# A change to a kernel

A Trainium2 kernel in raw Bass. Each change is traced through the code before it is run; then its result is given, and at the end why.

## The inputs

From the reference program:

~~~python
D_MODEL = 1024
BATCH = 1
SEQ = 512
DEPTH = 1
GRID_W = 64
CTX_LEN = 256
MIX_WIDTH = D_MODEL
HG_WIDTH = MIX_WIDTH // 2
HG_HEADS = 4
HG_KDIM = 128
HG_KEYS = HG_HEADS * HG_KDIM
HG_VDIM = HG_WIDTH // HG_HEADS
SC_WIDTH = MIX_WIDTH - HG_WIDTH
CONV_W = 3
CHUNK = 32
N_EXPERTS = 16
EC_CAPACITY = 2
EXPERT_DFF = 2 * D_MODEL
N_MOD = 6
EPS = 1e-6
IN_COLS = 3 * HG_KEYS + 2 * HG_WIDTH + 3 * SC_WIDTH
PLE_DIM = 256
NSA_HEADS = 8
NSA_GROUPS = 2
NSA_HPG = NSA_HEADS // NSA_GROUPS
HEAD_DIM = 64
CMP_LEN = 32
CMP_STRIDE = 16
CMP_HIDDEN = 256
SEL_LEN = 64
SEL_TOP = 16
WINDOW = 512
Q_BLOCK = 128
FORCE_SCORE = 1e4
CONV_CH = 512
CONV_WIDTH = 31
D_FF = 2816
FFN_CONV_WIDTH = 3
NEG = -1e30
NSA_Q = NSA_HEADS * HEAD_DIM
NSA_KV = 3 * 2 * NSA_GROUPS * HEAD_DIM
NSA_GATE = 3 * NSA_HEADS
CONV_IN = 2 * CONV_CH
MERGE = 2 * D_MODEL
N_IN = NSA_Q + NSA_KV + NSA_GATE + CONV_IN + MERGE
_drawn_inputs = setup_inputs
def setup_inputs(seed=0):
    out = dict(first_inputs(seed))
    for name, value in second_inputs(seed + 1).items():
        if name != "x":
            out[name + "_2"] = value
    return out
def setup_inputs(seed=0):
    import zlib
    import numpy as np
    out = dict(_drawn_inputs(seed))
    spreads = {}
    factors = {'ctx': 7.592,
     'c_ctx': 8.0,
     'norm_mix': 4.583,
     'norm_ffn': 7.118,
     'hg_norm': 8.0,
     'g_mix_2': 2.791,
     'cmp_pos_k_2': 24.063,
     'cmp_pos_v_2': 22.939,
     'conv_b_2': 4.027,
     'conv_ln_g_2': 2.899,
     'conv_ln_b_2': 8.0,
     'b_conv_out_2': 4.956,
     'ffn_conv_b_2': 4.112,
     'g_ple_2': 27.463}
    for name, (base, spread) in spreads.items():
        noise = np.random.default_rng([zlib.crc32(name.encode()), seed]).standard_normal(out[name].shape)
        drawn = base * np.exp(spread * noise) if base else spread * noise
        out[name] = jnp.asarray(drawn.astype(out[name].dtype))
    for name, factor in factors.items():
        out[name] = (out[name] * factor).astype(out[name].dtype)
    return out
~~~

## The kernel

This version passes the check below. Parts that the changes do not touch are left out, as marked.

~~~python
from contextlib import ExitStack
import concourse.bass as bass
from concourse import mybir
F32 = mybir.dt.float32
F32R = mybir.dt.float32r
I32 = mybir.dt.int32
ALU = mybir.AluOpType
ACT = mybir.ActivationFunctionType
AX = mybir.AxisListType
P = 128
T = 512
D = 1024
# ... lines 13 to 17 left out
SEMS = (
# ... lines 19 to 23 left out
    "a_mix", "v_mix", "xt", "sq", "sqs", "wsq", "a_route", "v_route", "pe_back", "xt_back", "v_gather", "a_up", "v_up", "hT", "ys",
# ... lines 25 to 33 left out
def build_program(nc, I, out):
    ctx = ExitStack()
    with ctx:
        s = {n: ctx.enter_context(nc.semaphore("s_" + n)) for n in DMA_SEMS + SEMS}
        at, bank_of, count = {}, {}, {}
        def up(ins, name, *key):
            ins.then_inc(s[name], 1)
            count[name] = at[(name, *key)] = at[name] = count.get(name, 0) + 1
        def so_far(name):
            return count.get(name, 0)
        def val(name, *key):
            return at.get((name, *key) if key else name, 1) if counting else at[(name, *key) if key else name]
# ... lines 46 to 53 left out
        ctx.enter_context(nc.sbuf_tensor("gap", [P, 16], F32))
        low, high = lay("low", 0, M, F32), lay("high", M, NW - M, F32)
        banks = [ctx.enter_context(nc.psum_tensor(f"bank{i}", [P, 512], F32)) for i in range(8)]
# ... lines 57 to 130 left out
        osb, osq = gE, v3(mem(2048, M + 2048), 4)
# ... lines 132 to 175 left out
        last, ssq, red = small[:, 118:122], small[:, 122:138], small[:, 138:142]
# ... lines 177 to 303 left out
        ZF, VI, ZB, QC, GC, GATEC, VC_, GATEB, WO = range(9)
# ... lines 305 to 347 left out
        def v_divide(v, c, pieces=range(4)):
            for i in pieces:
                z = quarter(c, i)
                v.wait_ge(s["hi"], val("hi", c, i))
                up(v.tensor_tensor(low_part(c)[:, z], whole(c)[:, z], high_part(c)[:, z].bitcast(F32), ALU.subtract),
                   "lo_v", c, i)
# ... lines 354 to 369 left out
        def sync(sp):
# ... lines 371 to 430 left out
            for n in (0, 1, 2, 15, *range(3, 15), *range(16, NBLK)):
# ... lines 432 to 440 left out
                if n == 15:
                    sp.wait_ge(s["v_mix"], val("v_mix", "on", 3))
# ... lines 443 to 504 left out
        def freed(c):
            fixed = {ZF: ("pe_proj", "cgate", 0, 1), VI: ("pe_proj", "vctx", 1), ZB: ("pe_proj", "sigb", 3),
                     QC: ("pe_proj", "q", 3), GC: ("pe_proj", "gtok", 3), GATEC: ("pe_fill", "c", 3),
# ... lines 508 to 520 left out
        def tensor(pe):
            turn = {"order": list(range(8)), "i": 0}
            free, ready = {}, set()
            def after(b):
                if b in free:
                    pe.wait_ge(s[free[b][0]], val(*free[b]))
            def take(key, *reader):
# ... lines 528 to 530 left out
                free[b], bank_of[key] = reader, b
                return banks[b]
            def claim(b, key, *reader):
                after(b)
                free[b], bank_of[key] = reader, b
                return banks[b]
# ... lines 537 to 668 left out
                    o = take(("cf", t, half), "a_proj", "cf", t, half)
                    up(turn_blocks(o, [ctok[:, t, 512 * half + 128 * j:512 * half + 128 * j + 128] for j in range(4)]),
                       "pe_proj", "cf", t, half)
            pe.wait_ge(s["rows"], 16 * len(rows1))
            o = take(("pt2",), "v_pre", "pt2")
            up(turn_blocks(o, [stage[:, i, :] for i in range(1, 5)]), "pe_pre", "pt2")
            turn["order"], turn["i"] = [4, 5, 6, 7], 0
            for t in range(4):
                o = take(("vtok", t), "a_proj", "vtok", t)
                up(project_tokens(o, VI, t, UH, UL), "pe_proj", "vtok", t)
                if t == 1:
                    ctx_gate(ZF, 0)
            for t in range(2):
                o = take(("vctx", t), "a_proj", "vctx", t)
                up(project_tokens(o, VI, t, HCH, HCL), "pe_proj", "vctx", t)
            ctx_state(0)
            ctx_gate(ZB, 1)
            for h in range(4):
                o = take(("sigb", h), "a_proj", "sigb", h)
                up(project(o[:, :], ZB, h, UH, UL), "pe_proj", "sigb", h)
            ctx_state(1)
            for h in range(4):
                o = take(("q", h), "a_proj", "q", h)
                up(project(o[:, :], QC, h, UH, UL), "pe_proj", "q", h)
            for t in range(4):
                o = take(("gtok", t), "a_proj", "gtok", t)
                up(project_tokens(o, GC, t, UH, UL), "pe_proj", "gtok", t)
            def ada_rows():
                pe.wait_ge(s["consts"], val("consts", "ones256"))
                pe.wait_ge(s["acc"], val("acc", 31))
                for b in range(2):
                    o = claim(b, ("adaR", b), "adaR", b)
                    part = acc[:, 2048 * b:2048 * b + 2048].rearrange("p (j g m) -> p g j m", j=4, g=4)
                    for g in range(4):
                        ins = pe.matmul(v3(o[32 * g:32 * g + 32, :], 4), ones256[:, 0:32], part[:, g], start=True, stop=True)
                    up(ins, "pe_ada", "rows", b)
            def ada_rest():
                o = claim(3, ("adaR",), "adaT", "rest")
                for b in range(2):
                    pe.wait_ge(s["adaR"], val("adaR", b))
                    for j in range(4):
                        n = 32 * b + 8 * j
                        ins = pe.matmul(o[:, n:n + 8].rearrange("p (g r) -> p g r", r=2), adarows[b][:, 128 * j:128 * j + 128],
                                        ident[:, 0:P:32].unsqueeze(2).to_broadcast([P, 4, 2]), start=True, stop=True)
                up(ins, "pe_ada", "rest")
            def conv(which, j):
                c, reader = VC_, ("v_fill", "u", j)
                o = take(("cv", which, j), *reader)
                up(project(o[:, :], c, j, UH, UL), "pe_fill", which, j)
            def conv_half(which, j, half):
                c, reader = (GATEB, ("v_fill", "yb", j)) if which == "b" else (GATEC, ("a_fill", "c", j))
                if half == 0:
                    claim(6, ("cv", which, j), *reader)
                ins = project(banks[6][:, :], c, j, UH, UL, ks=range(4 * half, 4 * half + 4))
                if half:
                    up(ins, "pe_fill", which, j)
            def gla(d):
                K = gK[d]
                pe.wait_ge(s["v_gla"], val("v_gla", "gates", d))
                for t in range(4):
                    o = take(("kt", d, t), "a_gla" if t % 2 else "v_gla", "kt", d, t)
                    up(turn_blocks(o, [K[:, h, 128 * t:128 * t + 128] for h in range(4)]), "pe_gla", "kt", d, t)
                if d == 0:
                    ada_rest()
                def scored(t):
                    o = take(("sc", d, t), "v_gla", "sc", d, t)
                    z = slice(128 * t, 128 * t + 128)
                    for h in range(4):
                        ins = pe.matmul(o[:, 128 * h:128 * h + 128], gE[:, h, z], gD[:, h, z], start=True, stop=True)
                    up(ins, "pe_scores", d, t)
                scored(0)
                for t in range(4):
                    if t < 3:
# ... lines 742 to 748 stand in the diff
                                        vtok[:, t, 128 * h:128 * h + 128], start=d == 0 and h == 0, stop=False,
                                        skip_group_check=True)
                    up(ins, "pe_gla", "o", d, t)
                def scan_products(i):
                    os_ = [(n_, take(("kv", d, n_), "state", d, n_)) for n_ in (i, i + 1) if n_ < 15]
                    if i == 0:
                        pe.wait_ge(s["v_gla"], val("v_gla", "kt", d, 2))
                        pe.wait_ge(s["a_gla"], val("a_gla", "kt", d, 3))
                    for h in range(4):
                        for n_, o in os_:
                            t, c = divmod(15 - n_ if d else n_, 4)
                            pp = slice(32 * c, 32 * c + 32)
                            ins = pe.matmul(o[:, 128 * h:128 * h + 128], gB[pp, t, 128 * h:128 * h + 128],
                                            vtok[pp, t, 128 * h:128 * h + 128], start=True, stop=True)
                    up(ins, "pe_scan", d, i)
                def from_states(q):
                    pe.wait_ge(s["state"], val("state", d, 4 * q + 2))
                    if q == 0:
                        pe.wait_ge(s["v_proj"], val("v_proj", "s0", d))
                    for h in range(4):
                        for i in range(4 * q, 4 * q + 4):
                            n = 15 - i if d else i
                            t, c = divmod(n, 4)
                            prev = Sring[:, (i - 1) % 7, h, :] if i else S0[:, d, h, :]
                            ins = pe.matmul(banks[t][32 * c:32 * c + 32, 128 * h:128 * h + 128],
                                            gD[:, h, 32 * n:32 * n + 32], prev, start=False, stop=False,
                                            skip_group_check=True)
                    up(ins, "pe_inter", d, q)
                turn["order"], turn["i"] = [4, 5, 7], 0
                for i in range(8):
                    scan_products(2 * i)
                    conv_half("b" if d else "c", i // 2, i % 2)
                    if i in (2, 4, 6, 7):
                        from_states((i - 1) // 2)
                turn["order"], turn["i"] = [4, 5, 6, 7], 0
            ada_rows()
            gla(0)
            for j in range(4):
                conv("v", j)
            gla(1)
            mixh = [MH[:, k, :] for k in range(4)] + YH
            mixl = [ML[:, k, :] for k in range(4)] + [YL[:, k, :] for k in range(4)]
            def wout(c, os_, js, ks, first, last_, *ready_key):
                wh, wl = tiles(c, 8)
                for k in ks:
                    weights(c, k, 8)
                    if k >= 4:
                        pe.wait_ge(s["g_y"], val("g_y", k - 4))
                    else:
                        pe.wait_ge(s["v_mix"], val("v_mix", "ml", 3))
                    for o, j in zip(os_, js):
                        z = slice(128 * j, 128 * j + 128)
                        ins = three(o[:, :], wh[:, k, z], wl[:, k, z], mixh[k], mixl[k], k == first, k == last_)
                return ins
            def square_sum(g, *reader):
                o = take(("st", g), *reader)
                pe.wait_ge(s["sqs"], val("sqs", g, 7))
                up(pe.matmul(o[:, :], onesD, SUMMED[g], start=True, stop=True), "pe_sq", g, 7, 0)
            res = [take(("res", j), "xt", "res", j) for j in range(4)]
            wout(WO, res, range(4), range(4, 8), 4, 3)
            turn["order"] = [0, 1, 2, 3]
            for t in range(4):
                o = take(("mix", t), "v_mix", "ml", t)
                pe.wait_ge(s["v_mix"], val("v_mix", "on", t))
                up(turn_blocks(o, [osb[:, t, 128 * h:128 * h + 128] for h in range(4)]), "pe_mix", "o", t)
            for t in range(4):
                pe.wait_ge(s[f"x{t // 2}"], 32)
                for half in range(2):
                    o = take(("xr", t, half), "a_mix", "xr", t, half)
                    up(turn_blocks(o, [xres[:, t, 512 * half + 128 * j:512 * half + 128 * j + 128] for j in range(4)]),
                       "pe_mix", "xr", t, half)
            for j in range(4):
                up(wout(WO, [res[j]], [j], range(4), 4, 3), "pe_mix", "res", j)
# ... lines 822 to 856 left out
            def keep_busy(n):
                for _ in range(n):
                    pe.matmul(banks[spare][:, 0:256], ident, ones256, start=True, stop=True)
            def token_rows(t, half, js=range(4)):
                if js[0] == 0:
                    take(("h2", t, half), "a_route", "h2", t, half)
                o = banks[bank_of["h2", t, half]]
# ... lines 864 to 927 left out
            def expert_up(p, kind, k, *between):
# ... lines 929 to 933 left out
                for r in range(2):
                    pe.wait_ge(s["v_gather"], val("v_gather", "xs", p, 2 * k + r))
                    for fc in range(4):
                        o = banks[4 * kind + fc]
# ... lines 938 to 1184 left out
            def compressed_values(i):
# ... lines 1186 to 1188 left out
                for g in range(2):
                    ins = pe.matmul(banks[i % 2][64 * g:64 * g + 64, :], VC[32 * i:32 * i + 32, g, :],
# ... lines 1191 to 1193 left out
            def values(un):
                i, br = un // 2, un % 2
                Tb, ob = PTr[un % 2], (un // 2) % 2
                if br == 0:
                    after(ob)
                    free[ob] = ("ol", i)
                elif i:
                    compressed_values(i)
                for kt in range(4):
                    n = min(kt, 2)
                    reader = "turned_v" if n == 1 else "turned_a"
                    for g in range(2):
                        pe.wait_ge(s[reader], val(reader, un, g, n))
                        ins = pe.matmul(banks[ob][64 * g:64 * g + 64, 128 * kt:512], VS[:, br, kt, 64 * g:64 * g + 64],
# ... lines 1208 to 1324 left out
        def scalar(a):
            def bank(*key):
                return banks[bank_of[key]] if key in bank_of else banks[0]
# ... lines 1328 to 1336 left out
            def square(g, d, ready_key, which=0, gain=1.0):
# ... lines 1338 to 1343 left out
                up(a.activation(bufs[k % 2], XT[:, d, :], ACT.Square, scale=gain), "sq", g, d, which)
# ... lines 1345 to 1352 left out
            for i in range(4):
                if i % 2 == 0:
                    a.wait_ge(s[f"x{i // 2}"], 16)
                up(a.activation(xn[:, i, :], xtok[:, i, :], ACT.Square, accum_out=ss[:, i:i + 1]), "a_pre", "sqx", i)
# ... lines 1357 to 1381 left out
            for i in range(2):
                if i:
                    a.wait_ge(s["a_pre"], val("a_pre", "sqc", 0))
                up(a.activation(xn[:, 3, :], ctok[:, i, :], ACT.Square, accum_out=ss[:, 4 + i:5 + i]), "a_pre", "sqc", i)
# ... lines 1386 to 1420 left out
                if d:
                    a.wait_ge(s["pe_scores"], val("pe_scores", 0, 3))
                    a.wait_ge(s["state"], val("state", 0, 14))
                a.activation(dec, gB.rearrange("p h (n c) -> p h n c", c=32)[:, :, :, 0 if d else 31], ACT.Exp)
                up(a.activation(gE, gB, ACT.Exp, scale=-1.0), "a_gla", "e", d)
                if d:
                    a.wait_ge(s["pe_inter"], val("pe_inter", 0, 3))
                up(a.activation(gD, gB, ACT.Exp), "a_gla", "d", d)
            def tokens(d):
                for t in (1, 3):
                    a.wait_ge(s["pe_gla"], val("pe_gla", "kt", d, t))
                    up(copy(gB[:, t, :], bank("kt", d, t)[:, :]), "a_gla", "kt", d, t)
            a.wait_ge(s["pe_proj"], val("pe_proj", "zf"))
            for h in range(4):
                up(a.activation(gA[:, h, :], bank("sig", h)[:, :], ACT.Sigmoid), "a_proj", "sig", h)
            for t in range(2):
                for half in range(2):
                    a.wait_ge(s["pe_proj"], val("pe_proj", "cf", t, half))
                    up(copy(CF[:, 4 * half:4 * half + 4, 128 * t:128 * t + 128], v3(bank("cf", t, half)[:, :], 4)),
                       "a_proj", "cf", t, half)
            a.wait_ge(s["v_proj"], val("v_proj", "hcm"))
            up(copy(HCH, CF), "a_proj", "hch")
            for t in range(4):
                a.wait_ge(s["pe_proj"], val("pe_proj", "vtok", t))
                up(copy(vtok[:, t, :], bank("vtok", t)[:, :]), "a_proj", "vtok", t)
                if t == 1:
                    ctx_gate(0)
            a_divide(a, ZB)
            for t in range(2):
                a.wait_ge(s["pe_proj"], val("pe_proj", "vctx", t))
                up(copy(vctx[:, t, :], bank("vctx", t)[:, :]), "a_proj", "vctx", t)
            ctx_gate(1)
            for h in range(4):
                a.wait_ge(s["pe_proj"], val("pe_proj", "sigb", h))
                a.wait_ge(s["acc"], val("acc", 21))
                up(a.activation(U[:, h, :], bank("sigb", h)[:, :], ACT.Sigmoid), "a_proj", "sigb", h)
                if h == 0:
                    a_divide(a, QC)
            for h in range(4):
                a.wait_ge(s["pe_proj"], val("pe_proj", "q", h))
                up(copy(qT[:, h, :], bank("q", h)[:, :]), "a_proj", "q", h)
                if h == 1:
                    a_divide(a, GC)
            gates(0)
            for t in range(4):
                a.wait_ge(s["pe_proj"], val("pe_proj", "gtok", t))
                up(a.activation(gtok[:, t, :], bank("gtok", t)[:, :], ACT.Silu), "a_proj", "gtok", t)
                if t == 1:
                    a_divide(a, GATEC)
            for b in range(2):
                a.wait_ge(s["pe_ada"], val("pe_ada", "rows", b))
                up(copy(adarows[b], bank("adaR", b)[:, :]), "adaR", b)
            tokens(0)
            for j in range(4):
                a.wait_ge(s["pe_fill"], val("pe_fill", "c", j))
                up(copy(u[:, j, :], bank("cv", "c", j)[:, :]), "a_fill", "c", j)
                if j < 2:
                    a_divide(a, VC_, [2 * j, 2 * j + 1])
            gates(1)
            a_divide(a, GATEB)
            for j in range(2):
                a.wait_ge(s["v_fill"], val("v_fill", "u", j))
                up(a.activation(ymix[:, j, :], u[:, j, :], ACT.Copy, scale=col["conv_w"][:, 4 + j:5 + j]), "a_fill", "y0", j)
            tokens(1)
            for j in range(2, 4):
                a.wait_ge(s["v_fill"], val("v_fill", "u", j))
                up(a.activation(ymix[:, j, :], u[:, j, :], ACT.Copy, scale=col["conv_w"][:, 4 + j:5 + j]), "a_fill", "y0", j)
            for j in range(4):
                a.wait_ge(s["v_fill"], val("v_fill", "yb", j))
                if j < 3:
                    a.wait_ge(s["v_fill"], val("v_fill", "y2", j + 1))
                up(copy(YH[j], ymix[:, j, :]), "a_fill", "yh", j)
                if j < 2:
# ... lines 1494 to 1505 stand in the diff
                z = slice(128 * t, 128 * t + 128)
                a.wait_ge(s["pe_mix"], val("pe_mix", "o", t))
                up(copy(MH[:, :, z], v3(bank("mix", t)[:, :], 4)), "a_mix", "mh", t)
            for t in range(4):
                for half in range(2):
                    a.wait_ge(s["pe_mix"], val("pe_mix", "xr", t, half))
                    up(copy(XT[:, 4 * half:4 * half + 4, 128 * t:128 * t + 128], v3(bank("xr", t, half)[:, :], 4)),
                       "a_mix", "xr", t, half)
            a_divide(a, WO + 1)
            for d in range(8):
                square(1, d, ("res", d))
            a.activation(small[:, 592:593], epst, ACT.Sqrt)
            a.wait_ge(s["pe_route"], val("pe_route", "aff"))
            up(a.activation(roott, v3(bank("aff")[:, 0:256], 4)[:, :, 32], ACT.Sqrt, bias=epst), "a_route", "root")
            a.activation(small[:, 593:594], epst, ACT.Exp)
            a.wait_ge(s["v_route"], val("v_route", "affs"))
            up(a.activation(flat(aff), flat(aff), ACT.Exp), "a_route", "affe")
            for t in range(4):
                for half in range(2):
                    a.wait_ge(s["pe_route"], val("pe_route", "h2", t, half))
                    up(a.activation(H2[:, t, 512 * half:512 * half + 512], bank("h2", t, half)[:, :], ACT.Copy,
                                    scale=rtok[:, t:t + 1]), "a_route", "h2", t, half)
            def ple_kept(n):
                t, h = divmod(n, 2)
                a.wait_ge(s["pe_ple"], val("pe_ple", "e", n))
                up(copy(E[:, t, 512 * h:512 * h + 512], bank("e", n)[:, :]), "a_ple", "e", n)
            for p in range(8):
                a.wait_ge(s["pe_up"], val("pe_up", p, 0, 3))
                if p:
                    a.wait_ge(s["v_up"], val("v_up", p - 1, 3))
                for fc in range(4):
                    up(a.activation(stm[:, fc, :], bank("up", p, 0, fc)[:, :], ACT.Silu), "a_up", p, fc)
                if p == 3:
                    for n in range(4):
                        ple_kept(n)
                if p:
                    a.wait_ge(s["pe_down"], val("pe_down", p - 1, 3))
                if p == 1:
                    for j in range(8):
                        a.wait_ge(s["pe_back"], val("pe_back", j))
                        up(copy(XT[:, j, :], bank("back", j)[:, :]), "xt_back", j)
                for fc in range(4):
                    a.wait_ge(s["pe_up"], val("pe_up", "h", p, fc))
                    up(copy(flat(hT[:, 4 * fc:4 * fc + 4, :]), bank("hT", p, fc)[:, :]), "hT", p, fc)
                if p == 2:
                    for j in range(2):
                        a.wait_ge(s["pe_ple"], val("pe_ple", "pt", j))
                        up(copy(ptokT[:, j, :], bank("pt", j)[:, :]), "a_ple", "pt", j)
                if p == 3:
                    for n in range(4, 7):
                        ple_kept(n)
                a.wait_ge(s["pe_down"], val("pe_down", p, 3))
                if p:
                    a.wait_ge(s["pe_comb"], val("pe_comb", p - 1, 7))
                if p == 7:
                    up(copy(ys[:, 0:128], bank("y", p, 0)[:, 0:128]), "ys", p, "first")
                    up(copy(ys[:, 128:512], bank("y", p, 0)[:, 128:512]), "ys", p, 0)
                    continue
                for f in range(2):
                    up(copy(ys[:, 512 * f:512 * f + 512], bank("y", p, f)[:, :]), "ys", p, f)
                if p == 3:
                    ple_kept(7)
            a_divide(a, CG, [0])
            for d in range(8):
                a.wait_ge(s["xt"], val("xt", "moe", 7, d))
                a.wait_ge(s["v_fin1"], val("v_fin1", "gain"))
                up(a.activation(U2H[:, d, :], XT[:, d, :], ACT.Copy, scale=gain12[:, d:d + 1]), "u2h", 1, d)
                square(2, d, ("moe", 7, d))
                if d < 3:
                    a_divide(a, CG, [d + 1])
            a.activation(small[:, 592:593], epst, ACT.Ln)
            a_divide(a, CV)
            a.wait_ge(s["pe_sq"], val("pe_sq", 2, 7, 0))
# ... lines 1579 to 1625 left out
            def high_output(i):
# ... lines 1627 to 1629 left out
                up(copy(OH[:, i, :], banks[i % 2][:, :]), "oh", i)
# ... lines 1631 to 1681 left out
            for d in range(8):
# ... lines 1683 to 1686 left out
                if d == 3:
                    for j in range(4):
                        a.wait_ge(s["v_mrg"], val("v_mrg", "xc", j))
                        up(a.activation(csq[:, j, :], CO[:, j, :], ACT.Square), "a_mrg", "csq", j)
# ... lines 1691 to 1771 left out
            def squares(t, h):
# ... lines 1773 to 1775 left out
                up(a.activation(spent[t % 2], Y[:, t, 512 * h:512 * h + 512], ACT.Square, accum_out=ssf[:, t, h:h + 1]),
# ... lines 1777 to 1798 left out
        def vector(v):
            def bank(*key):
                return banks[bank_of[key]] if key in bank_of else banks[0]
# ... lines 1802 to 1829 left out
            for t in range(4):
                if t == 3:
                    ada_bias(ada_order[0])
                    v_divide(v, ZF, [0])
# ... lines 1834 to 1856 left out
            v_divide(v, ZF, [1])
# ... lines 1858 to 1860 left out
            v_divide(v, ZF, [2])
# ... lines 1862 to 1869 left out
            v_divide(v, ZF, [3])
# ... lines 1871 to 1888 left out
            up(v.tensor_tensor(lb, lb0, lbm, ALU.mult), "v_pre", "lb0")
            own_wait("v_pre")
            up(v.tensor_scalar(oml, lb, -1.0, 1.0, ALU.mult, ALU.add), "v_pre", "lb1")
            own_wait("v_pre")
            up(v.tensor_scalar(noml, oml, -1.0, None, ALU.mult), "v_pre", "lb")
            def ctx_gate(d):
                v.wait_ge(s["a_proj"], val("a_proj", "cln", d, 3))
                for h in range(4):
                    _, o_, n_ = gate_scalars(d, h)
                    x_ = cB[:, h, ::-1] if d else cB[:, h, :]
                    v.tensor_tensor_scan(x_, ones256, x_, 0.0, ALU.mult, ALU.add)
                    up(v.tensor_scalar(cA[:, h, :], cA[:, h, :], n_, o_, ALU.mult, ALU.add), "v_proj", "ck1", d, h)
                own_wait("v_proj")
                up(v.tensor_copy(last, cB[:, :, 0 if d else 255]), "v_proj", "last", d)
                v.wait_ge(s["a_proj"], val("a_proj", "cexp", d, 3))
                up(v.tensor_tensor(cA, cA, cB, ALU.mult), "v_proj", "kc", d)
            def ctx_state(d):
                for t in range(2):
                    v.wait_ge(s["pe_proj"], val("pe_proj", "ck", d, t))
                    up(v.tensor_copy(cK[:, t, :], bank("ck", d, t)[:, :]), "v_proj", "ck", d, t)
                v.wait_ge(s["pe_proj"], val("pe_proj", "s0", d))
                up(v.tensor_copy(S0[:, d, :, :].rearrange("p h v -> p (h v)"), bank("s0", d)[:, :]), "v_proj", "s0", d)
            def ada_sums(n0, n1):
                for n in range(n0, n1):
                    k, q = divmod(n, 4)
                    i, filled = ada_slot(n)
                    o = acc[:, 1024 * q:1024 * q + 1024]
                    v.wait_ge(s[f"g{i}"], 16 * filled + 16)
                    if k == 0:
                        v.wait_ge(s["a_pre"], val("a_pre", "cp"))
                        ins = v.tensor_scalar(o, ada_in[i], CP[:, k, 0:1], None, ALU.mult)
                    else:
                        v.wait_ge(s["acc"], val("acc", n - 4))
                        ins = v.scalar_tensor_tensor(out=o, in0=ada_in[i], scalar=CP[:, k, 0:1], in1=o, op0=ALU.mult, op1=ALU.add)
                    up(ins, "acc", n)
            def gates(d):
                K = gK[d]
                v.wait_ge(s["a_gla"], val("a_gla", "ln", d, 3))
                for h in range(4):
                    _, o_, n_ = gate_scalars(d, h)
                    x_ = gB[:, h, ::-1] if d else gB[:, h, :]
                    v.tensor_tensor_scan(x_, resets, x_, 0.0, ALU.mult, ALU.add)
                    ins = v.tensor_scalar(K[:, h, :], K[:, h, :], n_, o_, ALU.mult, ALU.add)
                up(ins, "v_gla", "k", d)
                if d:
                    gated(0)
                v.wait_ge(s["a_gla"], val("a_gla", "e", d))
                up(v.tensor_tensor(gE, gE, K, ALU.mult), "v_gla", "ek", d)
                v.wait_ge(s["a_gla"], val("a_gla", "d", d))
                v.wait_ge(s["a_proj"], val("a_proj", "q", 3))
                v.tensor_tensor(gD, gD, qT, ALU.mult)
                db = dec.rearrange("p h n -> p (h n)").unsqueeze(2).to_broadcast([P, 64, 32])
                v.wait_ge(s["v_gla"], val("v_gla", "ek", d))
                up(v.tensor_tensor(K.rearrange("p h (n c) -> p (h n) c", c=32), gE.rearrange("p h (n c) -> p (h n) c", c=32),
                                   db, ALU.mult), "v_gla", "gates", d)
            v_divide(v, VI)
            v.wait_ge(s["pe_pre"], val("pe_pre", "pt2"))
            up(v.tensor_copy(flat(PT[:, 1:5, :]), bank("pt2")[:, :]), "v_pre", "pt2")
            v.wait_ge(s["consts"], val("consts", "all"))
            v.wait_ge(s["a_proj"], val("a_proj", "cf", 1, 1))
            for d in range(8):
                ins = v.tensor_scalar(CF[:, d, :], CF[:, d, :], mod[:, 1, d:d + 1], adaT[:, d, 1:2], ALU.mult, ALU.add)
            up(ins, "v_proj", "hcm")
            v.wait_ge(s["a_proj"], val("a_proj", "hch"))
            up(v.tensor_tensor(HCL, CF, HCH.bitcast(F32), ALU.subtract), "v_proj", "hc")
            ada_sums(0, 12)
            ctx_gate(0)
            v_divide(v, ZB)
            ctx_state(0)
            ada_sums(12, 22)
            ctx_gate(1)
            v_divide(v, QC)
            ctx_state(1)
# ... lines 1962 to 1974 stand in the diff
                v.wait_ge(s["a_fill"], val("a_fill", "c", j))
                up(v.tensor_tensor(u[:, j, :], bank("cv", "v", j)[:, :], u[:, j, :], ALU.mult), "v_fill", "u", j)
            def convolved(j):
                y, x_ = (z.rearrange("p (r c) -> p r c", c=64) for z in (ymix[:, j, :], u[:, j, :]))
                v.wait_ge(s["v_fill"], val("v_fill", "u", j))
                v.wait_ge(s["a_fill"], val("a_fill", "y0", j))
                up(v.scalar_tensor_tensor(out=y[:, :, 1:64], in0=x_[:, :, 0:63], scalar=cw[:, j:j + 1], in1=y[:, :, 1:64],
                                          op0=ALU.mult, op1=ALU.add), "v_fill", "y1", j)
                v.wait_ge(s["v_fill"], val("v_fill", "y1", j))
                up(v.scalar_tensor_tensor(out=y[:, :, 0:63], in0=x_[:, :, 1:64], scalar=cw[:, 8 + j:9 + j], in1=y[:, :, 0:63],
                                          op0=ALU.mult, op1=ALU.add), "v_fill", "y2", j)
            def gla(d):
                for t in (0, 2):
                    v.wait_ge(s["pe_gla"], val("pe_gla", "kt", d, t))
                    up(v.tensor_copy(gB[:, t, :], bank("kt", d, t)[:, :]), "v_gla", "kt", d, t)
                if d == 0:
                    v.wait_ge(s["pe_ada"], val("pe_ada", "rest"))
                    up(v.tensor_tensor(adaT[:, 16:48, :], bank("adaR")[:, 0:64].rearrange("p (t r) -> p t r", r=2),
                                       col["b_ada"][:, 16:48].unsqueeze(2).to_broadcast([P, 32, 2]), ALU.add), "adaT", "rest")
                if d:
                    v.wait_ge(s["pe_gla"], val("pe_gla", "o", 0, 3))
                for i in range(2):
                    up(v.memset(scT[i], 0.0), "v_gla", "sc0", d, i)
                mk = blkmask[d].bitcast(I32).unsqueeze(1).to_broadcast([P, 4, 128])
                own_wait("v_gla")
                for t in range(4):
                    v.wait_ge(s["pe_scores"], val("pe_scores", d, t))
                    if t > 1:
                        v.wait_ge(s["pe_gla"], val("pe_gla", "o", d, t - 2))
# ... lines 2004 to 2010 stand in the diff
                        prev = Sring[:, (i - 1) % 7, :, :] if i else S0[:, d, :, :]
                        if i:
                            v.wait_ge(s["state"], val("state", d, i - 1))
                        if i > 6:
                            v.wait_ge(s["pe_inter"], val("pe_inter", d, (i - 6) // 4))
                        elif d:
                            v.wait_ge(s["pe_inter"], val("pe_inter", 0, 3))
                        v.wait_ge(s["pe_scan"], val("pe_scan", d, i - i % 2))
                        for h in range(4):
                            ins = v.scalar_tensor_tensor(out=Sring[:, i % 7, h, :], in0=prev[:, h, :], scalar=dec[:, h, n:n + 1],
                                                         in1=bank("kv", d, i)[:, 128 * h:128 * h + 128], op0=ALU.mult,
                                                         op1=ALU.add)
# ... lines 2023 to 2035 stand in the diff
            gates(1)
            for j in range(1, 4):
# ... lines 2038 to 2047 stand in the diff
            own_wait("v_mix")
            for t in range(4):
                o4 = v3(osb[:, t, :], 4)
                up(v.tensor_tensor(o4, o4, ssq[:, 4 * t:4 * t + 4].unsqueeze(2).to_broadcast([P, 4, 128]), ALU.mult),
                   "v_mix", "os", t)
                own_wait("v_mix")
                up(v.tensor_tensor(osb[:, t, :], osb[:, t, :], gtok[:, t, :], ALU.mult), "v_mix", "on", t)
            for t in range(4):
                z = slice(128 * t, 128 * t + 128)
                v.wait_ge(s["a_mix"], val("a_mix", "mh", t))
                up(v.tensor_tensor(ML[:, :, z], v3(bank("mix", t)[:, :], 4), MH[:, :, z].bitcast(F32), ALU.subtract),
                   "v_mix", "ml", t)
            v_divide(v, WO + 1)
            v.wait_ge(s["a_mix"], val("a_mix", "xr", 3, 1))
            v.wait_ge(s["adaT"], val("adaT", "rest"))
            v.memset(flat(WRm), 0.0)
            up(v.tensor_copy(msrc[:, 8:16], adaT[:, 24:32, 0]), "v_route", "shift")
            up(v.scalar_tensor_tensor(out=msrc[:, 0:8], in0=adaT[:, 32:40, 0], scalar=1.0, in1=col["norm_ffn"],
                                      op0=ALU.add, op1=ALU.mult), "v_route", "msrc")
            v.wait_ge(s["v_route"], val("v_route", "msrc"))
            up(v.tensor_tensor(WRm[:, :, 0:16], WR, msrc[:, 0:8].unsqueeze(2).to_broadcast([P, 8, 16]), ALU.mult),
               "v_route", "wrm")
            for d in range(8):
                if d == 4:
                    v.wait_ge(s["pe_route"], val("pe_route", "brow"))
                    up(v.tensor_copy(brow, bank("brow")[:, 0:16]), "v_route", "brow")
                    v.wait_ge(s["pe_route"], val("pe_route", "mt"))
                    up(v.tensor_copy(mT, bank("mt")[0:16, 0:128]), "v_route", "mT")
                if d == 5:
                    v.wait_ge(s["pe_route"], val("pe_route", "mp"))
                    for h in range(2):
                        z = slice(64 * h, 64 * h + 64)
                        ins = v.tensor_copy(mperm[z, :].rearrange("p (v k r) -> p v k r", v=2, k=4),
                                            bank("mp")[z, 0:32].rearrange("p (r v k h) -> p v k r h", r=2, v=2, k=4)[:, :, :, :, h])
                    up(ins, "v_route", "mp")
                v.wait_ge(s["pe_mix"], val("pe_mix", "res", d))
                up(v.scalar_tensor_tensor(out=XT[:, d, :], in0=bank("res", d)[:, :], scalar=adaT[:, 16 + d, 0:1],
                                          in1=XT[:, d, :], op0=ALU.mult, op1=ALU.add), "xt", "res", d)
            v.wait_ge(s["pe_sq"], val("pe_sq", 1, 7, 0))
            up(v.tensor_copy(sums, bank("st", 1)[0:64, :]), "v_route", "lg")
            v.wait_ge(s["pe_route"], val("pe_route", "aff"))
            turned = v3(bank("aff")[:, 0:256], 4)
            v.wait_ge(s["a_route"], val("a_route", "root"))
            up(v.reciprocal(rtok, roott), "v_route", "rtok")
            own_wait("v_route")
            up(v.tensor_tensor(aff, turned[:, :, 0:16], rtok.unsqueeze(2).to_broadcast([P, 4, 16]), ALU.mult),
               "v_route", "affl")
            own_wait("v_route")
            up(v.tensor_tensor(aff, aff, brow.unsqueeze(1).to_broadcast([P, 4, 16]), ALU.add), "v_route", "affb")
            rb = red.unsqueeze(2).to_broadcast([P, 4, 16])
            own_wait("v_route")
            up(v.tensor_reduce(red, aff, AX.X, ALU.max), "v_route", "mx")
            own_wait("v_route")
            up(v.tensor_tensor(aff, aff, rb, ALU.subtract), "v_route", "affs")
            v.wait_ge(s["a_route"], val("a_route", "affe"))
            up(v.tensor_reduce(red, aff, AX.X, ALU.add), "v_route", "sm")
            own_wait("v_route")
            up(v.reciprocal(red, red), "v_route", "rs")
            own_wait("v_route")
            up(v.tensor_tensor(aff, aff, rb, ALU.mult), "v_route", "affn")
            v.wait_ge(s["pe_route"], val("pe_route", "affT"))
            up(v.tensor_copy(wk[0], bank("affT")[0:16, :]), "v_route", "affT")
            for r in range(8):
                o8 = top[:, 8 * r:8 * r + 8]
                own_wait("v_route")
                up(v.max(o8, wk[r % 2]), "v_route", "max", r)
                own_wait("v_route")
                up(v.match_replace(out=wk[1 - r % 2], in_to_replace=o8, in_values=wk[r % 2], imm_value=-1.0), "v_route", "rep", r)
            own_wait("v_route")
            up(v.tensor_scalar(wk[0], wk[0], 0.0, None, ALU.is_lt), "v_route", "hit")
            own_wait("v_route")
            up(v.tensor_tensor_scan(wk[1], ones256[0:16, 0:1].to_broadcast([16, T]), wk[0], 0.0, ALU.mult, ALU.add), "v_route", "place")
            v.wait_ge(s["pe_route"], val("pe_route", "hit"))
# ... lines 2121 to 2187 left out
                    up(v.tensor_tensor(o, bank("up", p, 1, fc).rearrange("a (p k) -> a p k", k=4),
                                       stm[:, fc, :].rearrange("a (p k) -> a p k", k=4), ALU.mult), "v_up", p, fc)
# ... lines 2190 to 2223 left out
            for d in range(1, 8):
# ... lines 2225 to 2228 left out
                if d in (1, 3, 5):
                    v_divide(v, CG, [d // 2 + 1])
# ... lines 2231 to 2244 left out
            v_divide(v, CV)
# ... lines 2246 to 2269 left out
            for j in range(4):
# ... lines 2271 to 2278 left out
                if j == 1:
                    v_divide(v, KV)
# ... lines 2281 to 2295 left out
            v_divide(v, KVG)
# ... lines 2297 to 2307 left out
            v_divide(v, Q2)
# ... lines 2309 to 2364 left out
            def low_output(i):
                v.wait_ge(s["oh"], val("oh", i))
                up(v.tensor_tensor(OL[:, i, :], banks[i % 2][:, :], OH[:, i, :].bitcast(F32), ALU.subtract), "ol", i)
# ... lines 2368 to 2377 left out
            for un in range(8):
# ... lines 2379 to 2385 left out
                if un > 3:
                    v_divide(v, WO2, [un - 4])
# ... lines 2388 to 2426 left out
            v_divide(v, GA1)
            conv_taps(13)
            for d in range(8):
                v.wait_ge(s["a_mrg"], val("a_mrg", "ga", d))
                up(v.tensor_tensor(YAo[:, d, :], YAo[:, d, :], ytmp[d % 2], ALU.mult), "v_mrg", "ga", d)
                if d in (1, 5):
                    v_divide(v, GA1 + 1 if d == 1 else GB1)
# ... lines 2434 to 2439 left out
            v_divide(v, GB1 + 1)
# ... lines 2441 to 2455 left out
            v_divide(v, CO2)
# ... lines 2457 to 2461 left out
            for d in range(8):
# ... lines 2463 to 2469 left out
                if d in (1, 2, 3, 4):
                    v_divide(v, WO3, [d - 1])
            merged_rest(7)
            v_divide(v, WO3 + 1)
# ... lines 2474 to 2477 left out
            for d in range(8):
# ... lines 2479 to 2485 left out
                if d == 4:
                    v_divide(v, UP, [0, 1])
                    gained(3, 4, col["g_ffn"])
                    v_divide(v, UP, [2, 3])
# ... lines 2490 to 2493 left out
            v_divide(v, UP + 1)
# ... lines 2495 to 2512 left out
            for t in range(22):
# ... lines 2514 to 2526 left out
                if t > 1 and t % 2 == 0:
                    v_divide(v, UP + t // 2 + 1)
            for n in range(44):
# ... lines 2530 to 2536 left out
                for i, (k0, nk) in enumerate(KD):
                    if kk - k0 == nk // 2:
                        v_divide(v, DN + 3 * h + i + 1)
# ... lines 2540 to 2547 left out
            v_divide(v, PG + 1)
# ... lines 2549 to 2682 left out
~~~

## The check

Each version is built for the chip and then run in the instruction-level simulator with its race detector on. The run must end, and the outputs must be finite and agree with the reference within bounds. A version can fail by a data race, a semaphore race, a deadlock, NaN or inf, wrong values, a read of memory that it has not written, or a refusal by the build. The simulator fills memory that was never written with NaN and refuses most reads of bytes that still belong to an earlier tile.

## Change 1, to the kernel above

~~~diff
--- before.py
+++ after.py
@@ -742,7 +742,7 @@
                         scored(t + 1)
                     if d == 0:
                         after(t)
-                        free[t] = ("v_mix" if t % 2 else "a_mix", "osb", t)
+                        free[t] = (("v_mix", "osb", 0), ("a_mix", "osq", 1), ("a_mix", "osb", 2), ("a_mix", "osb", 3))[t]
                     pe.wait_ge(s["v_gla"], val("v_gla", "sc", d, t))
                     for h in range(4):
                         ins = pe.matmul(banks[t][:, 128 * h:128 * h + 128], scT[t % 2][:, 128 * h:128 * h + 128],
@@ -1494,12 +1494,11 @@
                     a_divide(a, WO, [2 * j, 2 * j + 1])
             a.wait_ge(s["pe_inter"], val("pe_inter", 1, 3))
             for t in range(4):
-                if t % 2 == 0:
+                if t == 1:
+                    a.wait_ge(s["v_mix"], val("v_mix", "osb", 1))
+                up(a.activation(osq[:, t, :], banks[t][:, :], ACT.Square), "a_mix", "osq", t)
+                if t > 1:
                     up(copy(osb[:, t, :], banks[t][:, :]), "a_mix", "osb", t)
-                    a.wait_ge(s["a_mix"], val("a_mix", "osb", t))
-                else:
-                    a.wait_ge(s["v_mix"], val("v_mix", "osb", t))
-                up(a.activation(osq[:, t, :], osb[:, t, :], ACT.Square), "a_mix", "osq", t)
             a.wait_ge(s["v_mix"], val("v_mix", "ssq", 3))
             up(a.activation(ssq, ssq, ACT.Sqrt, bias=epst, scale=1.0 / 128), "a_mix", "ssq")
             for t in range(4):
@@ -1962,13 +1961,12 @@
             ada_sums(22, 32)
             v_divide(v, GC)
             gates(0)
+            v_divide(v, GATEC)
             grow = gainrow.unsqueeze(1).to_broadcast([P, 4, 128])
             v.wait_ge(s["small"], 64)
-            for t in range(4):
+            def gate_gain(t):
                 v.wait_ge(s["a_proj"], val("a_proj", "gtok", t))
                 up(v.tensor_tensor(v3(gtok[:, t, :], 4), v3(gtok[:, t, :], 4), grow, ALU.mult), "v_proj", "gtok", t)
-                if t == 1:
-                    v_divide(v, GATEC)
             cw = col["conv_w"]
             def gated(j):
                 v.wait_ge(s["pe_fill"], val("pe_fill", "v", j))
@@ -2004,7 +2002,6 @@
                     up(v.copy_predicated(v3(scT[t % 2], 4), mk, v3(bank("sc", d, t)[:, :], 4)), "v_gla", "sc", d, t)
                 if d:
                     v_divide(v, GATEB)
-                    convolved(0)
                 for i in range(16):
                     n = 15 - i if d else i
                     if i < 15:
@@ -2023,13 +2020,15 @@
                         up(ins, "state", d, i)
                     if d == 0 and i in (4, 6, 8, 10):
                         v_divide(v, VC_, [i // 2 - 2])
+                    if d == 0 and i in (5, 7, 9, 11):
+                        gate_gain((i - 5) // 2)
                     if d and i in (3, 7, 11, 15):
                         j = i // 4
                         v.wait_ge(s["pe_fill"], val("pe_fill", "b", j))
                         v.wait_ge(s["v_fill"], val("v_fill", "y2", j))
                         up(v.tensor_tensor(ymix[:, j, :], bank("cv", "b", j)[:, :], ymix[:, j, :], ALU.mult), "v_fill", "yb", j)
-                    if d and i in (1, 3, 6):
-                        convolved({1: 1, 3: 2, 6: 3}[i])
+                    if d and i in (1, 3, 6, 9):
+                        convolved({1: 0, 3: 1, 6: 2, 9: 3}[i])
                     if d and i in (5, 7, 9, 11):
                         v_divide(v, WO, [(i - 5) // 2])
             gla(0)
@@ -2038,10 +2037,11 @@
                 gated(j)
             gla(1)
             v.wait_ge(s["pe_inter"], val("pe_inter", 1, 3))
-            for t in range(4):
-                if t % 2:
-                    up(v.tensor_copy(osb[:, t, :], banks[t][:, :]), "v_mix", "osb", t)
+            up(v.tensor_copy(osb[:, 1, :], banks[1][:, :]), "v_mix", "osb", 1)
+            for t in range(4):
                 v.wait_ge(s["a_mix"], val("a_mix", "osq", t))
+                if t == 0:
+                    up(v.tensor_copy(osb[:, 0, :], banks[0][:, :]), "v_mix", "osb", 0)
                 up(v.tensor_reduce(ssq[:, 4 * t:4 * t + 4], v3(osq[:, t, :], 4), AX.X, ALU.add), "v_mix", "ssq", t)
             v.wait_ge(s["a_mix"], val("a_mix", "ssq"))
             up(v.reciprocal(ssq, ssq), "v_mix", "rs")
~~~

### Trace

1. Hunks in order.
- PE `gla`: `free[t]` for banks 0 to 3 now names (v_mix osb 0), (a_mix osq 1), (a_mix osb 2), (a_mix osb 3).
- ACT mix loop: `osq[:, t, :]` is squared straight from `banks[t]`; ACT copies `osb` for t = 2, 3 only; at t = 1 it waits for v_mix osb 1.
- DVE after `gates(0)`: `v_divide(v, GATEC)` moves up; the `gtok` gain loop becomes `gate_gain(t)`.
- DVE `gla`: `convolved(0)` before the state loop is removed.
- DVE state loop: `gate_gain` at d = 0, i = 5, 7, 9, 11; `convolved` 0 to 3 at d = 1, i = 1, 3, 6, 9.
- DVE mix: copies bank 1 to `osb[:, 1]` first, and bank 0 to `osb[:, 0]` after osq 0.

2. Bank readers in the mix phase. The Trainium skill, "PSUM — Partial Sum Buffer", states that two engines on one bank and quadrant at once collide, two readers included. Both engines first wait on `pe_inter` (1, 3).
- Bank 0: ACT squares it, DVE waits `val("a_mix", "osq", 0)` and then copies. Ordered.
- Bank 1: DVE copies it, ACT waits `val("v_mix", "osb", 1)` and then squares. Ordered.
- Banks 2, 3: only ACT reads them, twice each.
A cycle between these waits? DVE's osb 1 needs only `pe_inter`; ACT's osq 0 needs only `pe_inter`; ACT's osq 1 needs osb 1, which DVE issues before its wait on osq 0. None forms.

3. Release of banks 0 to 3 to PE. `take(("mix", t), ...)` waits on `free`. The last reader of bank 0 is v_mix osb 0, itself after osq 0; of bank 1, a_mix osq 1, after DVE's copy. For banks 2 and 3 it is a_mix osb t. With b the earlier count, a_mix runs osq0 = b+1, osq1 = b+2, osq2 = b+3, osb2 = b+4, osq3 = b+5, osb3 = b+6. A count of b+4 needs both readers of bank 2, and b+6 both of bank 3. All four keys are still produced, so the release is sound.

4. `osb` writes and reads. DVE's "os" step reads `osb[:, t]` after `val("a_mix", "ssq")` = b+7, which covers osb2 and osb3. `osb[:, 0]` and `osb[:, 1]` come from DVE, and `own_wait("v_mix")` follows the reciprocal; its body is left out. `osb` aliases `gE`, last read by PE in `scored`, which precedes `from_states(3)` in matmul order. `osq` is a separate region written at the same point as before. ACT reading PSUM into SBUF is legal.

5. `gate_gain`. It waits a_proj gtok t, which ACT issues before `tokens(0)`, and DVE reaches i = 5 later. `gtok` is next read by the "on" step; between lie DVE waits on later own increments such as `val("state", d, i - 1)`. `v.wait_ge(s["small"], 64)` still precedes it. The earlier `v_divide(v, GATEC)` waits on `hi`, which ACT gives at gtok t = 1, after PE's gtok projections; those use GC, already divided. No cycle in the printed lines.

6. `convolved` against the "yb" step at d = 1. The DVE order in the loop body is: state update, the "yb" block for `i in (3, 7, 11, 15)` with `j = i // 4`, then `convolved`.
- i = 1: `convolved(0)`.
- i = 3: yb 0 waits y2 0, issued at i = 1; then `convolved(1)`.
- i = 6: `convolved(2)`; i = 7: yb 1, y2 1 issued at i = 3.
- i = 9: `convolved(3)`; i = 11: yb 2; i = 15: yb 3.
Every y2 j is issued before DVE's own wait on it, so DVE does not block on itself.

7. Does moving `convolved(3)` from i = 6 to i = 9 reach ACT? ACT runs, for j = 0 to 3: wait yb j; `if j < 3: a.wait_ge(s["v_fill"], val("v_fill", "y2", j + 1))`; copy `YH[j]`; and `if j < 2: a_divide(a, WO, [2 * j, 2 * j + 1])`.
- j = 0: needs yb 0 (i = 3) and y2 1 (end of i = 3). WO pieces 0, 1 follow.
- DVE i = 5 and 7: `v_divide(v, WO, [0])` and `[1]` wait `hi` WO 0, 1, available.
- j = 1: needs yb 1 (i = 7) and y2 2 (i = 6). WO pieces 2, 3 follow.
- DVE i = 9: `convolved(3)`, then WO piece 2; i = 11: piece 3. Available.
- j = 2: yb 2 (i = 11), y2 3 (i = 9). j = 3: yb 3.
These waits are all met.

8. Why ACT waits y2 j+1 before writing `YH[j]`: this points to `YH[j]` overlapping bytes that `convolved` reads, `u`. The layout lines are left out. The waits are by key and unchanged: YH[0] follows y2 1 and, by count, y2 0; YH[2] follows y2 3. One thing does move. Before, yb 1 at i = 7 implied y2 3 (i = 6), so YH[1] came after all reads of `u`; now YH[1] is ordered only after y2 0 to 2. Likewise YH[0] is written after y2 1 in both versions. The explicit wait names j+1, which fits an overlap with `u[:, j+1]` at most, and that wait is kept. The low part `YL`, signalled by `g_y`, is written in left-out lines.

9. PE side at d = 1. `conv_half("b", j, 0)` claims bank 6 at PE trip 2j and waits yb j−1. Trip 2 waits yb 0 (DVE i = 3), which needs scans 0 and 2 from trips 0 and 1, and `pe_fill` b 0 from trip 1. DVE i = 1 needs y0 0 from ACT, issued before `tokens(1)`, and `convolved(2)`, `(3)` need y0 2, 3, issued after `tokens(1)`; these now come later than before. The scan products of trip 1 take banks in order [4, 5, 7] and wait state 0, issued before `convolved(0)`. `convolved(0)` loses no wait: it carries u 0 and y0 0 itself. The delay only relaxes the chain.

10. Same-engine neighbours. The Trainium skill, "VectorE: DVE Perf Modes", warns that a same-engine read after a write needs a semaphore. `convolved` waits y1 before y2, yb waits y2, and consecutive `gate_gain` calls touch different `gtok` slices. In the mix loop the reduce reads `osq`, not the `osb` just copied. On ACT the removed self-wait guarded a read of `osb` that no longer exists.

11. Values. The square of the PSUM bank equals the square of its fp32 copy. The wait at n == 15 on v_mix "on" 3 is by key and follows the new count.

12. Forecast. No certain fault appears. The riskiest new accesses are the two-engine reads of banks 0 and 1, closed by `v.wait_ge(s["a_mix"], val("a_mix", "osq", t))` and `a.wait_ge(s["v_mix"], val("v_mix", "osb", 1))`. The remaining doubt is the later read of `u[:, 3]` against `YH` and `YL` writes, held by the y2 j+1 wait as far as printed; a race there is the likeliest failure. The version should pass.

Verdict before the run: it passes the check (chance of passing: 80 in 100).

### Result

The version passed the check. It also gave the right result on a Trainium2 chip.

## Why change 1 passed

A near version failed with a data race:

~~~text
PsumBankConflict: PSUM bank conflict (core 0): Activation READ(bank0) and the earlier DVE READ(bank0) both use PSUM bank 0, partitions 0-31, and nothing orders them: the earlier instruction is DVE instruction #333 and engine Activation is only synchronized with DVE instructions through #332.
Prior Instruction I-2885 : DVE TensorCopy wait:S[s_pe_inter]>=8 out=[dt.float32@f_30976_2048_set:[[2048, 128], [1, 512]]] in=[dt.float32@bank0_set:[[512, 128], [1, 512]]]  update:S[s_v_mix]++1
[cut]
~~~

From that version to this one:

~~~diff
--- before.py
+++ after.py
@@ -743,5 +743,5 @@
                     if d == 0:
                         after(t)
-                        free[t] = ("a_mix", "osb", t) if t % 2 else ("v_mix", "ssq", t)
+                        free[t] = (("v_mix", "osb", 0), ("a_mix", "osq", 1), ("a_mix", "osb", 2), ("a_mix", "osb", 3))[t]
                     pe.wait_ge(s["v_gla"], val("v_gla", "sc", d, t))
                     for h in range(4):
@@ -1495,6 +1495,8 @@
             a.wait_ge(s["pe_inter"], val("pe_inter", 1, 3))
             for t in range(4):
+                if t == 1:
+                    a.wait_ge(s["v_mix"], val("v_mix", "osb", 1))
                 up(a.activation(osq[:, t, :], banks[t][:, :], ACT.Square), "a_mix", "osq", t)
-                if t % 2:
+                if t > 1:
                     up(copy(osb[:, t, :], banks[t][:, :]), "a_mix", "osb", t)
             a.wait_ge(s["v_mix"], val("v_mix", "ssq", 3))
@@ -2036,8 +2038,9 @@
             gla(1)
             v.wait_ge(s["pe_inter"], val("pe_inter", 1, 3))
-            for t in range(4):
-                if t % 2 == 0:
-                    up(v.tensor_copy(osb[:, t, :], banks[t][:, :]), "v_mix", "osb", t)
+            up(v.tensor_copy(osb[:, 1, :], banks[1][:, :]), "v_mix", "osb", 1)
+            for t in range(4):
                 v.wait_ge(s["a_mix"], val("a_mix", "osq", t))
+                if t == 0:
+                    up(v.tensor_copy(osb[:, 0, :], banks[0][:, :]), "v_mix", "osb", 0)
                 up(v.tensor_reduce(ssq[:, 4 * t:4 * t + 4], v3(osq[:, t, :], 4), AX.X, ALU.add), "v_mix", "ssq", t)
             v.wait_ge(s["a_mix"], val("a_mix", "ssq"))
~~~

The risk was two engines reading one PSUM bank. ACT now squares `banks[t]` directly while DVE still copies some banks into `osb`. The rule comes from the Trainium skill, "PSUM — Partial Sum Buffer": two engines on one bank and quadrant at once collide, read against read included. The message applies the same rule.

In the near version DVE copied bank 0 ahead of `v.wait_ge(s["a_mix"], val("a_mix", "osq", t))`. That copy is I-2885, whose only wait is `s_pe_inter>=8`, the count for (1, 3): two directions of four increments. ACT squared bank 0 after the same wait and nothing more, which gives the reported READ(bank0) pair. Bank 2 was likely open in the same way (not run).

This version orders each shared bank. The copy of `banks[0]` stands under `if t == 0:` after the osq wait. For bank 1, DVE copies first and ACT holds its square with `a.wait_ge(s["v_mix"], val("v_mix", "osb", 1))`. Banks 2 and 3 are read by ACT alone here. No cycle forms, since the bank 1 copy precedes DVE's wait on osq 0.

In the kernel before the change each bank had one reader, and the square read `osb` in SBUF. The chip run gave the right result.

The trace in hindsight. Step 2 decided it: it applied the read-against-read rule bank by bank and named the two waits that order the readers of banks 0 and 1. The near version failed on the first of these: its copy of bank 0 stood before the osq wait. It read bank 1 with ACT alone, so the missing osb 1 wait was no fault there.

Step 8 rested on a guess about left-out layout lines, that `YH[j]` overlaps `u`. The pass settles that reading `u[:, 3]` later, at i = 9, raised no race with the `YH` or `YL` writes; it does not confirm the guessed overlap. Steps 3 and 9 rested on the left-out bank choice in `take`, and step 4 on the left-out body of `own_wait`. The pass also settles the deadlock questions of steps 5 to 7 and 9.

To carry over. When a change makes an engine read a PSUM bank directly instead of its SBUF copy, list every engine that reads each bank and find a semaphore between each pair; a shared wait on the producing matmul does not order two readers.
